# A change to a kernel

A Trainium2 kernel in Tile for eight cores. Each change is traced through the code before it is run; then its result is given, and at the end why.

## The inputs

From the reference program:

~~~python
D_MODEL = 1024
BATCH = 1
SEQ = 1024
DEPTH = 1
CTX_LEN = 256
GRID_W = 64
FOURIER_GROUPS = 4
FOURIER_GROUP_DIM = 128
FOURIER_WIDTH = FOURIER_GROUPS * FOURIER_GROUP_DIM
MLA_HEADS = 8
QK_NOPE_DIM = 64
QK_ROPE_DIM = 32
V_HEAD_DIM = 64
Q_LORA_RANK = 256
KV_LORA_RANK = 128
MIX_WIDTH = FOURIER_WIDTH + MLA_HEADS * V_HEAD_DIM
KV_COL = FOURIER_WIDTH + Q_LORA_RANK
IN_WIDTH = FOURIER_WIDTH + Q_LORA_RANK + KV_LORA_RANK + QK_ROPE_DIM
D_FF = -(-8 * D_MODEL // (3 * 256)) * 256
ROPE_BASE = 10000.0
NORM_EPS = 1e-6
Q_BLOCK = 128
kernel_name = "hybrid_fnet_mla_dit_block"
_drawn_inputs = setup_float32
def setup_float32(seed: int = 0) -> dict:
    key = jax.random.key(0)
    ks = jax.random.split(key, 20)
    f32 = jnp.float32
    def w(k, shape, fan_in):
        return jax.random.normal(k, shape, f32) * fan_in ** -0.5
    def gain(k, shape):
        return 1.0 + 0.1 * jax.random.normal(k, shape, f32)
    return {
        "x": jax.random.normal(ks[0], (BATCH, SEQ, D_MODEL), f32),
        "c": jax.random.normal(ks[1], (BATCH, D_MODEL), f32),
        "ctx": jax.random.normal(ks[2], (BATCH, CTX_LEN, D_MODEL), f32),
        "c_ctx": jax.random.normal(ks[3], (D_MODEL,), f32),
        "w_ada": w(ks[4], (DEPTH, D_MODEL, 6 * D_MODEL), D_MODEL),
        "b_ada": 0.02 * jax.random.normal(ks[5], (DEPTH, 6 * D_MODEL), f32),
        "g_pre_mix": gain(ks[6], (DEPTH, D_MODEL)),
        "g_post_mix": gain(ks[7], (DEPTH, D_MODEL)),
        "g_pre_ffn": gain(ks[8], (DEPTH, D_MODEL)),
        "g_post_ffn": gain(ks[9], (DEPTH, D_MODEL)),
        "w_in": w(ks[10], (DEPTH, D_MODEL, IN_WIDTH), D_MODEL),
        "g_q_a": gain(ks[11], (DEPTH, Q_LORA_RANK)),
        "w_q_b": w(ks[12], (DEPTH, Q_LORA_RANK, MLA_HEADS * (QK_NOPE_DIM + QK_ROPE_DIM)), Q_LORA_RANK),
        "g_kv_a": gain(ks[13], (DEPTH, KV_LORA_RANK)),
        "w_kv_b": w(ks[14], (DEPTH, KV_LORA_RANK, MLA_HEADS * (QK_NOPE_DIM + V_HEAD_DIM)), KV_LORA_RANK),
        "w_fourier": w(ks[15], (DEPTH, FOURIER_GROUPS, FOURIER_GROUP_DIM, FOURIER_GROUP_DIM), FOURIER_GROUP_DIM),
        "w_out": w(ks[16], (DEPTH, MIX_WIDTH, D_MODEL), MIX_WIDTH),
        "w_gate": w(ks[17], (DEPTH, D_MODEL, D_FF), D_MODEL),
        "w_up": w(ks[18], (DEPTH, D_MODEL, D_FF), D_MODEL),
        "w_down": w(ks[19], (DEPTH, D_FF, D_MODEL), D_FF),
    }
def setup_float32(seed=0):
    import zlib
    import numpy as np
    out = dict(_drawn_inputs(seed))
    spreads = {}
    factors = {'ctx': 4.186, 'g_q_a': 8.0}
    for name, (base, spread) in spreads.items():
        noise = np.random.default_rng([zlib.crc32(name.encode()), seed]).standard_normal(out[name].shape)
        drawn = base * np.exp(spread * noise) if base else spread * noise
        out[name] = __import__('jax').numpy.asarray(drawn.astype(out[name].dtype))
    for name, factor in factors.items():
        out[name] = (out[name] * factor).astype(out[name].dtype)
    return out
def setup_inputs():
    return {k: jnp.asarray(v).astype(jnp.bfloat16) for k, v in setup_float32(0).items()}
~~~

## The kernel

This version passes the check below.

~~~python
import math
from contextlib import ExitStack
import numpy as np
import ml_dtypes
import concourse.bass as bass
from concourse import mybir
from concourse.libnrt import PhysicalAddress, get_dma_mask_from_physical, logical_to_physical_core_id
BF = mybir.dt.bfloat16
F32 = mybir.dt.float32
ACT = mybir.ActivationFunctionType
ALU = mybir.AluOpType
AX = mybir.AxisListType
ALL = ("core_a", "core_b", "hbm")
RG = [list(range(8))]
EPS = 1e-6
T, D, F = 1024, 1024, 2816
KT = 8
NF = F // 256
def input_shard_spec():
    return {
        "x": (None, ALL, None),
        "c": (None, ALL),
        "c_ctx": (ALL,),
        "w_ada": (None, ALL, None),
        "ctx": (None, ALL, None),
        "w_kv_b": (None, None, ALL),
        "w_gate": (None, None, "hbm"),
        "w_up": (None, None, "hbm"),
        "w_down": (None, "hbm", None),
    }
def _tables():
    bf = ml_dtypes.bfloat16
    t = np.arange(T)
    ang = 2 * np.pi * ((t[:, None] * t[None, :]) % T) / T
    cs = np.cos(ang) / math.sqrt(T)
    sn = np.sin(ang) / math.sqrt(T)
    dft = np.zeros((8, 128, 4, 2, 2, 64), np.float32)
    for r in range(8):
        for k in range(4):
            for par in range(2):
                tau = slice(r * 128 + par, (r + 1) * 128, 2)
                dft[r, :, k, par, 0] = cs[k * 128:(k + 1) * 128, tau]
                dft[r, :, k, par, 1] = sn[k * 128:(k + 1) * 128, tau]
    c = np.arange(128)
    ac = 2 * np.pi * ((c[:, None] * c[None, :]) % 128) / 128
    cdft = np.concatenate([np.cos(ac), -np.sin(ac)], axis=1) / math.sqrt(128)
    half = 8
    inv = 10000.0 ** (-np.arange(half, dtype=np.float64) / half)
    row, col = t // 64, t % 64
    ar, acol = row[:, None] * inv[None], col[:, None] * inv[None]
    cos32 = np.concatenate([np.cos(ar), np.cos(ar), np.cos(acol), np.cos(acol)], 1)
    sin32 = np.concatenate([-np.sin(ar), np.sin(ar), -np.sin(acol), np.sin(acol)], 1)
    rope = np.concatenate([cos32, sin32], 1).reshape(8, 128, 64).astype(np.float32)
    ident = np.eye(128, dtype=np.float32)
    idd = np.zeros((128, 32), np.float32)
    idd[np.arange(64), np.arange(64) % 32] = 1.0
    consts = np.concatenate([ident, -ident, cdft, idd], axis=1)
    return (dft.reshape(8, 128, 1024).astype(bf), consts.astype(bf), rope)
def _phys(arm, r):
    return logical_to_physical_core_id(arm.logical - arm.logical % 8 + r, arm.node_id_4, trn_type="TRN2")
def _route(arm, r):
    ph = _phys(arm, r)
    pa = PhysicalAddress.from_phys(ph)
    return dict(pid=pa.pnc, routing_id=pa.rid, dma_engine_mask=get_dma_mask_from_physical(arm.pa.phys, ph))
def _engines(arm, src, dst):
    return bin(get_dma_mask_from_physical(_phys(arm, src), _phys(arm, dst))).count("1")
def kernel(tc, ins, outs):
    nc = tc.nc
    out = outs[0]
    V, S, G, P, SY = nc.vector, nc.scalar, nc.gpsimd, nc.tensor, nc.sync
    ET = mybir.EngineType
    dft_np, const_np, rope_np = _tables()
    dft_d = nc.inline_tensor(dft_np, name="dft_tab")
    const_d = nc.inline_tensor(const_np, name="const_tab")
    rope_d = nc.inline_tensor(rope_np, name="rope_tab")
    stack = ExitStack()
    sp = stack.enter_context(tc.sbuf_pool(name="sb", bufs=1))
    ps = stack.enter_context(tc.psum_pool(name="ps", bufs=1))
    def sb(shape, dt, name, **k):
        return sp.tile(shape, dt, name=name, **k)
    def psB(name, dt=F32):
        return ps.tile([128, 512 if dt == F32 else 1024], dt, name=name, tag="B", bufs=8)
    def flat(ap):
        return ap.rearrange("p a b -> p (a b)")
    cin = sb([128, 2], BF, "cin")
    rowsB = sb([59, 128], BF, "rowsB")
    rowsC = sb([24, 128], BF, "rowsC")
    consts = sb([128, 544], BF, "consts")
    ident, nident, cdft, idd = consts[:, 0:128], consts[:, 128:256], consts[:, 256:512], consts[0:64, 512:544]
    x_sb = sb([128, D], BF, "x_sb")
    ctx_sb = sb([64, D], BF, "ctx_sb")
    a1 = sb([128, 2048], BF, "a1", tag="tmp")
    a2 = sb([128, 4096], BF, "a2", tag="w8a")
    w_qkv = [sb([128, 4, 416], BF, f"w_qkv{i}") for i in range(2)]
    w_u = sb([128, KT, 512], BF, "w_u", tag="w8b")
    wq = sb([128, 2, 768], BF, "wq")
    wkv = sb([128, 128], BF, "wkv")
    rope = sb([128, 64], F32, "rope")
    dft = sb([128, 4, 256], BF, "dft")
    wf = sb([128, 4, 128], BF, "wf")
    wout = [sb([128, 4, D], BF, f"wout{i}") for i in range(2)]
    GCH = [(0, 4), (4, 4), (8, 3)]
    gate = [sb([128, KT, n * 128], BF, f"gate{f}") for f, n in GCH]
    up = [sb([128, KT, n * 128], BF, f"up{f}") for f, n in GCH]
    DCH = [(0, 4), (4, 4), (8, 3)]
    modall = sb([128, 9, 32], F32, "modall")
    kvT = sb([128, 8, 160], BF, "kvT")
    K = sb([128, 1280], BF, "K")
    Q = sb([128, T], BF, "Q")
    U = sb([128, 8, 512], BF, "U")
    m8 = sb([128, 9, 32], F32, "m8")
    attn = sb([128, 8, 64], BF, "attn")
    h2P = sb([128, KT, 128], BF, "h2P")
    yrecv = sb([128, D], BF, "yrecv")
    o_all = sb([128, 7, D], BF, "o_all")
    st = sb([128, 32], F32, "st")
    cols = sb([128, 83], F32, "cols")
    Vt = sb([128, 10, 65], BF, "Vt")
    mhalf = sb([128, 1], F32, "mhalf")
    phalf = sb([128, 1], F32, "phalf")
    wz = sb([128, 512], BF, "wz")
    ones = sb([128, 1], BF, "ones")
    V.memset(wz[:], 0.0)
    V.memset(st[:], 1.0)
    G.memset(mhalf[:], -0.5)
    G.memset(phalf[:], 0.5)
    G.memset(ones[:], 1.0)
    G.memset(Vt[:, :, 64:65], 1.0)
    G.memset(K[96:128, :], 0.0)
    G.memset(K[96:97, :], 1.0)
    G.memset(Q[96:128, :], 0.0)
    stack.enter_context(tc.manual_schedule(engines=None))
    w_ada, b_ada = ins["w_ada"], ins["b_ada"]
    wi = ins["w_in"][0].rearrange("(k p) c -> p k c", p=128)
    def rows(eng, dst, r0, n, src):
        eng.dma_start(out=dst[r0:r0 + n, :], in_=src.rearrange("(k p) -> k p", p=128))
    th = sb([128, 2], F32, "th")
    SY.dma_start(out=cin[:, 0:1], in_=ins["c"][0].rearrange("(p o) -> p o", o=1))
    S.dma_start(out=cin[:, 1:2], in_=ins["c_ctx"].rearrange("(p o) -> p o", o=1))
    SY.dma_start(out=a1[:], in_=w_ada[0, :, 0:2048])
    S.dma_start(out=x_sb[:], in_=ins["x"][0])
    S.activation(th[:], st[:, 30:32], ACT.Exp)
    rows(SY, rowsB, 0, 48, b_ada[0])
    rows(SY, rowsB, 48, 8, ins["g_pre_mix"][0])
    rows(SY, rowsB, 56, 1, ins["g_kv_a"][0])
    rows(SY, rowsB, 57, 2, ins["g_q_a"][0])
    for h in range(2):
        SY.dma_start(out=ctx_sb[32 * h:32 * h + 32, :], in_=ins["ctx"][0])
    SY.dma_start(out=consts[:], in_=const_d[:, :])
    SY.dma_start(out=w_qkv[0][:, 0:2, :], in_=wi[:, 0:2, 512:928])
    cc_stack = ExitStack()
    cc = cc_stack.enter_context(tc.collective(
        replica_groups=RG,
        shared_outs=[modall[:, 0:8, :], kvT[:], K[64:96, :], Q[0:96, :], U[:], m8[:, 0:8, :], attn[:], h2P[:], yrecv[:], o_all[:]],
        sems=14))
    (s_mod, s_kv, s_q, s_u, s_m8, s_at, s_h2, s_y, *s_o) = cc.sems
    def warm(n):
        pw = psB("pw")
        for _ in range(n):
            P.matmul(pw[:], lhsT=wz[:, 0:128], rhs=wz[:], start=True, stop=True)
    xh = sb([128, D], BF, "xh", tag="xh")
    ch = sb([64, D], BF, "ch")
    warm(8)
    S.activation(th[:], cin[:], ACT.Exp, scale=-1.0)
    V.tensor_scalar(th[:], th[:], 1.0, None, ALU.add)
    hc = sb([128, 2], F32, "hc")
    V.reciprocal(hc[:], th[:])
    sil = sb([128, 2], BF, "sil")
    V.tensor_tensor(sil[:], hc[:], cin[:], ALU.mult)
    pm1 = psB("pm1")
    for j in range(16):
        P.matmul(pm1[:, j * 2:j * 2 + 2], lhsT=a1[:, j * 128:(j + 1) * 128], rhs=sil[:], start=True, stop=True)
    mod1 = sb([128, 32], F32, "mod1")
    V.tensor_copy(mod1[:], pm1[:, 0:32])
    S.copy(w_qkv[0][0:1, 2, 0:1], mod1[0:1, 0:1])
    i_mod = cc.remote_dma_broadcast_einops(modall[:, 0:8, :], mod1[:], remote_sem=s_mod, repeat="R p c -> S p R c")
    warm(4)
    prB = psB("prB", BF)
    P.transpose(prB[:, 0:59], rowsB[:], ident[0:59, 0:59])
    warm(4)
    V.tensor_tensor_reduce(out=xh[:, 0:512], in0=x_sb[:, 0:512], in1=x_sb[:, 0:512], scale=1.0 / D, scalar=EPS, op0=ALU.mult,
                           op1=ALU.add, accum_out=st[:, 0:1])
    S.activation(xh[:, 512:1024], x_sb[:, 512:1024], ACT.Square, scale=D ** -0.5, accum_out=st[:, 10:11])
    G.tensor_scalar(st[:, 0:1], st[:, 0:1], st[:, 10:11], None, ALU.add)
    G.tensor_tensor(st[:, 1:2], st[:, 0:1], mhalf[:], ALU.pow)
    V.tensor_copy(cols[:, 0:59], prB[:, 0:59])
    g_pre, g_kv, g_q = cols[:, 48:56], cols[:, 56:57], cols[:, 57:59]
    V.tensor_copy(modall[:, 8, :].rearrange("p (j c) -> p j c", c=2), cols[:, 0:16].unsqueeze(2).to_broadcast([128, 16, 2]))
    V.tensor_tensor_reduce(out=ch[:, 0:256], in0=ctx_sb[:, 0:256], in1=ctx_sb[:, 0:256], scale=1.0 / D, scalar=EPS, op0=ALU.mult,
                           op1=ALU.add, accum_out=st[0:64, 2:3])
    SY.dma_start(out=w_qkv[0][:, 2:4, :], in_=wi[:, 2:4, 512:928])
    for h in range(2):
        SY.dma_start(out=w_qkv[1][:, 2 * h:2 * h + 2, :], in_=wi[:, 4 + 2 * h:6 + 2 * h, 512:928])
    pid = SY.partition_id()
    SY.dma_start(out=rope[:], in_=rope_d[bass.ds(pid, 1), :, :].rearrange("o p c -> p (o c)"))
    SY.dma_start(out=wq[:], in_=ins["w_q_b"][0].rearrange("(k p) c -> p k c", p=128))
    SY.dma_start(out=wkv[:], in_=ins["w_kv_b"][0])
    for h in range(2):
        SY.dma_start(out=w_u[:, 4 * h:4 * h + 4, :], in_=wi[:, 4 * h:4 * h + 4, 0:512])
    SY.dma_start(out=a2[:, 0:1024], in_=w_ada[0, :, 2048:3072])
    rows(SY, rowsC, 0, 8, ins["g_pre_ffn"][0])
    rows(SY, rowsC, 8, 8, ins["g_post_mix"][0])
    rows(SY, rowsC, 16, 8, ins["g_post_ffn"][0])
    S.activation(ch[:, 256:1024], ctx_sb[:, 256:1024], ACT.Square, scale=D ** -0.5, accum_out=st[0:64, 11:12])
    G.tensor_scalar(st[0:64, 3:4], st[0:64, 2:3], st[0:64, 11:12], None, ALU.add)
    G.tensor_tensor(st[0:64, 3:4], st[0:64, 3:4], mhalf[0:64, :], ALU.pow)
    V.tensor_scalar(xh[:, 0:512], x_sb[:, 0:512], st[:, 1:2], None, ALU.mult)
    S.activation(xh[:, 512:1024], x_sb[:, 512:1024], ACT.Copy, scale=st[:, 1:2])
    xT = sb([128, KT, 128], BF, "xT", tag="xT")
    cT = sb([128, KT, 32], BF, "cT")
    pxt = [psB("pxt", BF) for _ in range(2)]
    for k in range(8):
        P.transpose(pxt[k // 4][:, (k % 4) * 128:(k % 4 + 1) * 128], xh[:, k * 128:(k + 1) * 128], ident)
    S.copy(flat(xT[:, 0:4, :]), pxt[0][:, 0:512])
    warm(1)
    cc.wait_inc(s_mod, i_mod, acquire=[modall[:, 0:8, :]])
    mods = sb([128, 16, 2], F32, "mods")
    V.tensor_reduce(flat(mods[:]), modall[:].rearrange("p r c -> p c r"), AX.X, ALU.add)
    Ac = sb([128, 8, 2], F32, "Ac")
    V.scalar_tensor_tensor(Ac[:], mods[:, 8:16, :], 1.0, g_pre.unsqueeze(2).to_broadcast([128, 8, 2]), ALU.add, ALU.mult)
    V.tensor_copy(flat(xT[:, 4:8, :]), pxt[1][:, 0:512])
    dc = sb([64, 32], BF, "dc")
    dcf = sb([64, 32], F32, "dcf")
    G.tensor_scalar(dcf[:], idd, st[0:64, 3:4], None, ALU.mult)
    G.tensor_copy(dc[:], dcf[:])
    G.tensor_tensor(dc[32:64, :], dcf[32:64, :], dc[32:64, :], ALU.subtract)
    hT = sb([128, KT, 128], BF, "hT", tag="hT")
    hcT = sb([128, KT, 32], BF, "hcT")
    hcf = sb([128, KT, 32], F32, "hcf")
    HORD = (3, 0, 4, 1, 5, 6, 2, 7)
    for k in HORD:
        if k < 3:
            S.activation(hT[:, k, :], xT[:, k, :], ACT.Identity, bias=mods[:, k, 0:1], scale=Ac[:, k, 0:1])
        else:
            V.tensor_scalar(hT[:, k, :], xT[:, k, :], Ac[:, k, 0:1], mods[:, k, 0:1], ALU.mult, ALU.add)
    pct, pkv, pkc, pqa = psB("pct"), psB("pkv"), psB("pkc"), [psB("pqa") for _ in range(2)]
    for n, k in enumerate(HORD):
        if n == 2:
            for k2 in range(KT):
                P.matmul(pct[:, k2 * 32:(k2 + 1) * 32], lhsT=ctx_sb[:, k2 * 128:(k2 + 1) * 128], rhs=dc[:], start=True, stop=True)
        w = w_qkv[k // 4][:, k % 4, :]
        P.matmul(pkv[:, 0:160], lhsT=hT[:, k, :], rhs=w[:, 256:416], start=(n == 0), stop=(n == 7))
        for c in range(2):
            P.matmul(pqa[c][:, 0:128], lhsT=w[:, c * 128:(c + 1) * 128], rhs=hT[:, k, :], start=(n == 0), stop=(n == 7))
    S.copy(flat(cT[:]), pct[:, 0:256])
    KS = [slice(4 * h, 4 * h + 4) for h in range(2)]
    for ks in KS:
        V.tensor_tensor(hcf[:, ks, :], cT[:, ks, :], Ac[:, ks, 1:2].to_broadcast([128, 4, 32]), ALU.mult)
    for ks in KS:
        V.tensor_tensor(hcT[:, ks, :], hcf[:, ks, :], mods[:, ks, 1:2].to_broadcast([128, 4, 32]), ALU.add)
    for k in range(8):
        P.matmul(pkc[0:32, 0:160], lhsT=hcT[:, k, :], rhs=w_qkv[k // 4][:, k % 4, 256:416], start=(k == 0), stop=(k == KT - 1))
    kvn = sb([128, 160], BF, "kvn")
    kvc = sb([32, 160], BF, "kvc")
    qaT = sb([128, 2, 128], BF, "qaT")
    sqq = sb([128, 2, 128], BF, "sqq")
    jq = sb([128, 512], F32, "jq", tag="jq")
    S.activation(jq[:, 0:128], pkv[:, 0:128], ACT.Square, scale=128 ** -0.5, accum_out=st[:, 4:5])
    V.tensor_scalar(qaT[:, 0, :], pqa[0][:, 0:128], g_q[:, 0:1], None, ALU.mult)
    V.tensor_scalar(qaT[:, 1, :], pqa[1][:, 0:128], g_q[:, 1:2], None, ALU.mult)
    S.activation(sqq[:, 0, :], pqa[0][:, 0:128], ACT.Square)
    S.activation(sqq[:, 1, :], pqa[1][:, 0:128], ACT.Square)
    S.activation(jq[0:32, 128:256], pkc[0:32, 0:128], ACT.Square, scale=128 ** -0.5, accum_out=st[0:32, 5:6])
    S.copy(kvc[:, 128:160], pkc[0:32, 128:160])
    G.tensor_scalar(st[:, 6:7], st[:, 4:5], EPS, None, ALU.add)
    G.tensor_tensor(st[:, 6:7], st[:, 6:7], mhalf[:], ALU.pow)
    cosb, sinb = rope[:, 0:32], rope[:, 32:64]
    t1 = sb([128, 32], F32, "t1")
    t2 = sb([128, 2, 2, 8], F32, "t2")
    kr4 = pkv[:, 128:160].rearrange("p (a h e) -> p a h e", a=2, h=2)
    sn4 = sinb.rearrange("p (a h e) -> p a h e", a=2, h=2)
    V.tensor_tensor(t1[:], pkv[:, 128:160], cosb, ALU.mult)
    V.tensor_tensor(t2[:, :, 0, :], kr4[:, :, 1, :], sn4[:, :, 0, :], ALU.mult)
    V.tensor_tensor(t2[:, :, 1, :], kr4[:, :, 0, :], sn4[:, :, 1, :], ALU.mult)
    V.tensor_tensor(kvn[:, 128:160], t1[:], t2[:].rearrange("p a h e -> p (a h e)"), ALU.add)
    S.activation(kvn[:, 0:128], pkv[:, 0:128], ACT.Copy, scale=st[:, 6:7])
    mine_kv = sb([128, 160], BF, "mine_kv")
    mine_kr = sb([96, 160], BF, "mine_kr")
    wq3 = wq[:].rearrange("p k (h c) -> p k h c", c=96)
    pqr, pss, pt, ptr, pqn = psB("pqr"), psB("pss"), psB("pt", BF), psB("ptr", BF), psB("pqn")
    for k in range(2):
        P.matmul(pqr[:, 0:256], lhsT=qaT[:, k, :], rhs=wq3[:, k, :, 64:96], start=(k == 0), stop=(k == 1))
    for c in range(2):
        P.matmul(pss[:, 0:1], lhsT=sqq[:, c, :], rhs=ones[:], start=(c == 0), stop=(c == 1))
    P.transpose(ptr[64:96, 0:128], kvn[:, 128:160], ident)
    P.transpose(ptr[64:96, 128:160], kvc[:, 128:160], ident[0:32, 0:32])
    S.copy(mine_kr[64:96, :], ptr[64:96, 0:160])
    V.tensor_scalar(st[0:32, 7:8], st[0:32, 5:6], EPS, None, ALU.add)
    G.tensor_tensor(st[0:32, 7:8], st[0:32, 7:8], mhalf[0:32, :], ALU.pow)
    S.activation(kvc[:, 0:128], pkc[0:32, 0:128], ACT.Copy, scale=st[0:32, 7:8])
    for k in range(2):
        P.matmul(pqn[:], lhsT=qaT[:, k, :], rhs=wq3[:, k, :, 0:64], start=(k == 0), stop=(k == 1))
    P.transpose(pt[:, 0:128], kvn[:, 0:128], ident)
    P.transpose(pt[:, 128:160], kvc[:, 0:128], ident[0:32, 0:32])
    qs = sb([128, 8, 96], BF, "qs")
    qt1 = sb([128, 8, 32], F32, "qt1")
    qt2 = sb([128, 8, 2, 2, 8], F32, "qt2")
    qs1 = sb([128, 8, 32], F32, "qs1")
    rq = st[:, 9:10]
    pr3 = pqr[:, 0:256].rearrange("p (h c) -> p h c", c=32)
    V.tensor_scalar(st[:, 8:9], pss[:, 0:1], 1.0 / 256, EPS, ALU.mult, ALU.add)
    G.tensor_tensor(st[:, 9:10], st[:, 8:9], mhalf[:], ALU.pow)
    V.tensor_tensor(qt1[:], pr3, rope[:, 0:32].unsqueeze(1).to_broadcast([128, 8, 32]), ALU.mult)
    sn5 = rope[:, 32:64].rearrange("p (a b e) -> p a b e", a=2, b=2)
    q5 = pr3.rearrange("p h (a b e) -> p h a b e", a=2, b=2)
    for b in range(2):
        V.tensor_tensor(qt2[:, :, :, b, :], q5[:, :, :, 1 - b, :],
                        sn5[:, :, b, :].unsqueeze(1).to_broadcast([128, 8, 2, 8]), ALU.mult)
    V.tensor_tensor(qs1[:], qt1[:], qt2[:].rearrange("p h a b e -> p h (a b e)"), ALU.add)
    V.tensor_scalar(mine_kv[:], pt[:, 0:160], g_kv, None, ALU.mult)
    V.tensor_scalar(qs[:, :, 64:96], qs1[:], rq, None, ALU.mult)
    S.activation(qs[:, :, 0:64], pqn[:].rearrange("p (h c) -> p h c", c=64), ACT.Copy, scale=rq)
    i_kv = cc.remote_dma_broadcast_einops(K[64:96, :].rearrange("p (r c) -> p r c", r=8), mine_kr[64:96, :],
                                          remote_sem=s_kv, repeat="R p c -> S p R c")
    i_kv += cc.remote_dma_broadcast_einops(kvT[:], mine_kv[:], remote_sem=s_kv, repeat="R p c -> S p R c")
    pu = psB("pu")
    def u_mm(ks):
        for k in ks:
            P.matmul(pu[:], lhsT=hT[:, k, :], rhs=w_u[:, k, :], start=(k == 0), stop=(k == KT - 1))
    u_mm(range(3))
    mine_q = sb([96, 8, 128], BF, "mine_q")
    for h0, nh, eng in ((0, 3, V.tensor_copy), (3, 3, S.copy), (6, 2, V.tensor_copy)):
        pqt = psB("pqt", BF)
        for h in range(nh):
            P.transpose(pqt[0:96, h * 128:(h + 1) * 128], qs[:, h0 + h, :], ident)
        eng(flat(mine_q[:, h0:h0 + nh, :]), pqt[0:96, 0:nh * 128])
    u_mm(range(3, 8))
    i_q = cc.remote_dma_broadcast_einops(Q[0:96, :].rearrange("p (r c) -> p r c", r=8), mine_q[:],
                                         remote_sem=s_q, rearrange="R p S c -> S p R c")
    wo = ins["w_out"][0].rearrange("(k p) c -> p k c", p=128)
    wg = ins["w_gate"][0].rearrange("(k p) c -> p k c", p=128)
    wu = ins["w_up"][0].rearrange("(k p) c -> p k c", p=128)
    wd = ins["w_down"][0].rearrange("(k p) c -> p k c", p=128)
    def load_gu(i):
        f, n = GCH[i]
        SY.dma_start(out=gate[i][:], in_=wg[:, :, f * 128:(f + n) * 128])
        SY.dma_start(out=up[i][:], in_=wu[:, :, f * 128:(f + n) * 128])
    G.tensor_copy(wf[0:1, 0, 0:1], mine_q[0:1, 7, 0:1])
    G.tensor_copy(m8[:, 8, :], cols[:, 16:48])
    G.tensor_scalar(m8[:, 8, 16:24], m8[:, 8, 16:24], 1.0, None, ALU.add)
    SY.dma_start(out=wf[:], in_=ins["w_fourier"][0].rearrange("g c d -> c g d"))
    SY.dma_start(out=a2[:, 1024:4096], in_=w_ada[0, :, 3072:6144])
    mine_u = sb([128, 512], BF, "mine_u")
    S.copy(mine_u[:], pu[:])
    i_u = cc.remote_dma_broadcast_einops(U[:], mine_u[:], remote_sem=s_u, repeat="R p c -> S p R c")
    S.copy(dft[0:1, 0, 0:1], mine_u[0:1, 0:1])
    SY.dma_start(out=dft[:], in_=dft_d[bass.ds(pid, 1), :, :].rearrange("o p (k c) -> p (o k) c", c=256))
    SY.dma_start(out=wout[0][:], in_=wo[:, 0:4, :])
    cc.wait_inc(s_kv, i_kv, acquire=[kvT[:], K[64:96, :]])
    kflat = flat(kvT[:])
    pka, pkb, pkc2 = psB("pka"), psB("pkb"), psB("pkc2")
    for pk_, o, n in ((pka, 0, 512), (pkb, 512, 512), (pkc2, 1024, 256)):
        P.matmul(pk_[0:64, 0:n], lhsT=wkv[:, 0:64], rhs=kflat[:, o:o + n], start=True, stop=True)
    V.tensor_copy(K[0:64, 0:64], pka[0:64, 0:64])
    V.tensor_copy(K[0:64, 64:512], pka[0:64, 64:512])
    S.copy(K[0:64, 512:1024], pkb[0:64, :])
    S.copy(K[0:64, 1024:1280], pkc2[0:64, 0:256])
    mdft = sb([128, 4, 256], BF, "mdft")
    fA = sb([128, 4, 256], BF, "fA")
    mixT = sb([128, KT, 128], BF, "mixT")
    f_evac = []
    def f_weights(g2):
        pmc = psB("pmc")[:, 0:512]
        for gg in range(2):
            for q in range(2):
                P.matmul(pmc[:, gg * 256 + q * 128:gg * 256 + (q + 1) * 128], lhsT=cdft[:, q * 128:(q + 1) * 128],
                         rhs=wf[:, g2 * 2 + gg, :], start=True, stop=True)
        f_evac.append((mdft[:, g2 * 2:g2 * 2 + 2, :], pmc))
    pfs = {}
    fs = sb([128, 2, 4, 512], BF, "fs", tag="w8b")
    def f_fold(par, r):
        V.tensor_tensor(fs[:, par, r, :], U[:, r, :], U[:, r + 4, :], (ALU.add, ALU.subtract)[par])
    def f_copy(g):
        V.tensor_copy(fA[:, g, :].rearrange("p (q i par) -> p par q i", q=2, par=2),
                      pfs[g][:, 0:256].rearrange("p (par q i) -> p par q i", q=2, par=2))
    def f_time(g):
        pfs[g] = psB("pf")
        for par in range(2):
            for r in range(4):
                P.matmul(pfs[g][:, par * 128:(par + 1) * 128], lhsT=fs[:, par, r, g * 128:(g + 1) * 128],
                         rhs=dft[:, r, par * 128:(par + 1) * 128], start=(r == 0), stop=(r == 3))
    def f_chan(h):
        pf2 = psB("pf2")
        for g in range(2 * h, 2 * h + 2):
            for q in range(2):
                P.matmul(pf2[:, (g % 2) * 128:(g % 2 + 1) * 128], lhsT=mdft[:, g, q * 128:(q + 1) * 128],
                         rhs=fA[:, g, q * 128:(q + 1) * 128], start=(q == 0), stop=(q == 1))
        (S.copy, V.tensor_copy)[h](flat(mixT[:, 2 * h:2 * h + 2, :]), pf2[:, 0:256])
    cc.wait_inc(s_q, i_q, acquire=[Q[0:96, :]])
    sc = (64 + 32) ** -0.5
    mxb = sb([128, 8], BF, "mxb")
    rec = sb([128, 8], F32, "rec")
    mine_at = sb([128, 8, 64], BF, "mine_at")
    SHIFT, SAFE, NQ = 72.0, 146.0, T
    ksq = sb([96, 1280], BF, "ksq")
    qsq = sb([96, T], BF, "qsq")
    G.tensor_tensor(ksq[:], K[0:96, :], K[0:96, :], ALU.mult)
    G.tensor_tensor(qsq[:], Q[0:96, :], Q[0:96, :], ALU.mult)
    def sub_max(g):
        psub = psB("psub")
        for i in range(4):
            P.matmul(psub[:, i * 64:(i + 1) * 64], lhsT=Q[:, (4 * g + i) * 128:(4 * g + i + 1) * 128], rhs=K[:, 0:64],
                     start=True, stop=True)
        V.tensor_reduce(mxb[:, 4 * g:4 * g + 4], psub[:, 0:256].rearrange("p (t c) -> p t c", t=4), AX.X, ALU.max)
    def sub_row(g):
        for h in range(2):
            pmr = psB("pmr")
            for i in range(2):
                t = 4 * g + 2 * h + i
                P.matmul(pmr[96:128, i * 128:(i + 1) * 128], lhsT=mxb[:, t:t + 1].to_broadcast([128, 32]), rhs=nident,
                         start=True, stop=True, tile_position=(0, 96))
            o = g * 512 + h * 256
            if h or g:
                V.tensor_scalar(Q[96:128, o:o + 256], pmr[96:128, 0:256], -SHIFT / sc, None, ALU.add)
            else:
                S.activation(Q[96:128, o:o + 256], pmr[96:128, 0:256], ACT.Copy, bias=-SHIFT / sc)
    Gm = sb([128, D], BF, "Gm")
    Gf = sb([128, D], BF, "Gf")
    HS = [slice(n * 512, (n + 1) * 512) for n in range(2)]
    def g_mm(i, n):
        pg = psB("pg")
        for b in range(4):
            j = i * 4 + n * 4 + b
            P.matmul(pg[:, b * 128:(b + 1) * 128], lhsT=gcol[:, j:j + 1].to_broadcast([128, 128]), rhs=ident, start=True, stop=True)
        return pg
    fpos, fpes = {}, {}
    def fast_st(g, j):
        pst = psB("pst")
        P.matmul(pst[:], lhsT=K[:, j * 128:(j + 1) * 128], rhs=Q[:, g * 512:(g + 1) * 512], start=True, stop=True)
        pe = sb([128, 512], BF, "pexp", bufs=6)
        S.activation(pe[:], pst[:], ACT.Exp, scale=sc)
        fpes[(g, j)] = pe
    def fast_pv(g, j):
        if j == 0:
            fpos[g] = psB("po")
        for i in range(4):
            P.matmul(fpos[g][:, i * 65:(i + 1) * 65], lhsT=fpes[(g, j)][:, i * 128:(i + 1) * 128], rhs=Vt[:, j, :],
                     start=(j == 0 and i == 0), stop=(j == 9), skip_group_check=True)
    def fast_finish(g):
        po3 = fpos[g][:, 0:260].rearrange("p (h c) -> p h c", c=65)
        V.reciprocal(rec[:, 4 * g:4 * g + 4], po3[:, :, 64])
        V.tensor_tensor(mine_at[:, 4 * g:4 * g + 4, :], po3[:, :, 0:64],
                        rec[:, 4 * g:4 * g + 4].unsqueeze(2).to_broadcast([128, 4, 64]), ALU.mult)
    def fast(g, seq):
        for it in seq.split():
            (fast_st if it[0] == "J" else fast_pv)(g, int(it[1]))
    sub_max(0)
    sub_max(1)
    pv = [psB("pv0"), psB("pv1")]
    for j in range(10):
        P.matmul(pv[j // 8][:, (j % 8) * 64:(j % 8 + 1) * 64], lhsT=kflat[:, j * 128:(j + 1) * 128], rhs=wkv[:, 64:128],
                 start=(j % 8 == 0), stop=True, skip_group_check=True)
    S.copy(Vt[:, 0:8, 0:64], pv[0][:].rearrange("p (j c) -> p j c", c=64))
    S.copy(Vt[:, 8:10, 0:64], pv[1][:, 0:128].rearrange("p (j c) -> p j c", c=64))
    pm2 = psB("pm2")
    for j in range(8):
        P.matmul(pm2[:, j:j + 1], lhsT=a2[:, j * 128:(j + 1) * 128], rhs=sil[:, 0:1], start=True, stop=True)
    mod2 = sb([128, 32], F32, "mod2")
    sub_row(0)
    sub_row(1)
    V.tensor_copy(mod2[:, 0:8], pm2[:, 0:8])
    fast(0, "J0 J1")
    f_weights(0)
    f_weights(1)
    for dst, src in f_evac:
        V.tensor_copy(flat(dst), src[:])
    fast(0, "J2 J3 P0 J4 P1 J5 P2 J6 P3")
    fast(0, "J7 P4 J8 P5")
    prC = psB("prC", BF)
    P.transpose(prC[:, 0:24], rowsC[:], ident[0:24, 0:24])
    V.tensor_copy(cols[:, 59:83], prC[:, 0:24])
    g_pf, g_pm, g_po = (cols[:, 59 + 8 * i:67 + 8 * i] for i in range(3))
    pn = psB("pn")
    for j in range(10):
        P.matmul(pn[:, j:j + 1], lhsT=ksq[:, j * 128:(j + 1) * 128], rhs=ones[0:96, :], start=True, stop=True)
    for t in range(8):
        P.matmul(pn[:, 16 + t:17 + t], lhsT=qsq[:, t * 128:(t + 1) * 128], rhs=ones[0:96, :], start=True, stop=True)
    kx = sb([128, 1], BF, "kx")
    kmax = sb([128, 1], F32, "kmax")
    w1 = sb([128, 8], F32, "w1")
    w2 = sb([128, 8], F32, "w2")
    okb = sb([128, 2, 8], F32, "okb")
    cnt = sb([128, 1], F32, "cnt")
    cntb = sb([128, 1], BF, "cntb")
    flag = sb([1, 1], mybir.dt.int32, "flag")
    V.tensor_reduce(kmax[:], pn[:, 0:10], AX.X, ALU.max)
    V.tensor_scalar(kx[:], kmax[:], 1.02, None, ALU.mult)
    V.tensor_scalar(w1[:], mxb[:], SAFE / sc, None, ALU.add)
    V.tensor_tensor(w2[:], w1[:], w1[:], ALU.mult)
    V.tensor_scalar(okb[:, 0, :], w1[:], 0.0, None, ALU.is_ge)
    fast(0, "J9 P6")
    fast(1, "J0")
    fast(0, "P7")
    pk = psB("pk")
    P.matmul(pk[:, 0:128], lhsT=kx[:].to_broadcast([128, 128]), rhs=ident, start=True, stop=True)
    V.tensor_reduce(kmax[:], pk[:, 0:128], AX.X, ALU.max)
    V.tensor_scalar(w1[:], pn[:, 16:24], kmax[:], None, ALU.mult)
    V.tensor_tensor(okb[:, 1, :], w1[:], w2[:], ALU.is_le)
    V.tensor_tensor(w1[:], okb[:, 0, :], okb[:, 1, :], ALU.mult)
    V.tensor_reduce(cnt[:], w1[:], AX.X, ALU.add)
    V.tensor_copy(cntb[:], cnt[:])
    fast(1, "J1")
    fast(0, "P8")
    fast(1, "J2")
    fast(0, "P9")
    fast_finish(0)
    fast(1, "J3 P0")
    pm2b = psB("pm2b")
    for j in range(24):
        P.matmul(pm2b[:, j:j + 1], lhsT=a2[:, 1024 + j * 128:1152 + j * 128], rhs=sil[:, 0:1], start=True, stop=True)
    V.tensor_copy(mod2[:, 8:32], pm2b[:, 0:24])
    i_m8 = cc.remote_dma_broadcast_einops(m8[:, 0:8, :], mod2[:], remote_sem=s_m8, repeat="R p c -> S p R c")
    S.copy(wout[1][0:1, 0, 0:1], mod2[0:1, 0:1])
    SY.dma_start(out=wout[1][:], in_=wo[:, 4:8, :])
    pc = psB("pc")
    P.matmul(pc[0:1, 0:1], lhsT=cntb[:], rhs=ones[:], start=True, stop=True)
    V.tensor_copy(flag[:], pc[0:1, 0:1])
    cc.wait_inc(s_u, i_u, acquire=[U[:]])
    for i in range(6):
        f_fold(i % 2, i // 2)
    cc.wait_inc(s_m8, i_m8, acquire=[m8[:, 0:8, :]])
    mods2 = sb([128, 32], F32, "mods2")
    V.tensor_reduce(mods2[:], m8[:].rearrange("p r c -> p c r"), AX.X, ALU.add)
    gcol = sb([128, 16], BF, "gcol")
    G.tensor_tensor(gcol[:, 0:8], mods2[:, 0:8], g_pm, ALU.mult)
    G.tensor_tensor(gcol[:, 8:16], mods2[:, 24:32], g_po, ALU.mult)
    Bf = mods2[:, 8:16]
    Af = sb([128, 8], F32, "Af")
    G.tensor_tensor(Af[:], mods2[:, 16:24], g_pf, ALU.mult)
    for i in range(6, 8):
        f_fold(i % 2, i // 2)
    fast(1, "J4 P1 J5 P2 J6 P3")
    fast(1, "J7 P4")
    fast(1, "J8 P5 J9 P6 P7")
    pgm = [g_mm(0, 0)]
    fast(1, "P8")
    pgm.append(g_mm(0, 1))
    fast(1, "P9")
    fast_finish(1)
    for n in range(2):
        S.copy(Gm[:, HS[n]], pgm[n][:])
    okv = nc.values_load(flag[0:1, 0:1], min_val=0, max_val=1024)
    for g in range(4):
        f_time(g)
    with tc.If(okv < NQ):
        mxs = sb([128, 2, 3], F32, "mxs")
        fb = [psB("fb") for _ in range(4)]
        with tc.For_i(0, 4) as g:
            qg = bass.ds(g * 256, 256)
            for t in range(2):
                qq = Q[0:96, bass.ds(g * 256 + t * 128, 128)]
                for i, (o, n) in enumerate(((0, 512), (512, 512), (1024, 256))):
                    P.matmul(fb[i][:, 0:n], lhsT=qq, rhs=K[0:96, o:o + n], start=True, stop=True)
                    V.tensor_reduce(mxs[:, t, i:i + 1], fb[i][:, 0:n], AX.X, ALU.max)
            V.tensor_reduce(mxb[:, 0:2], mxs[:], AX.X, ALU.max)
            for t in range(2):
                P.matmul(fb[2][96:128, t * 128:(t + 1) * 128], lhsT=mxb[:, t:t + 1].to_broadcast([128, 32]), rhs=nident,
                         start=True, stop=True, tile_position=(0, 96))
            S.copy(Q[96:128, qg], fb[2][96:128, 0:256])
            for j in range(10):
                P.matmul(fb[j % 2][:, 0:256], lhsT=K[:, j * 128:(j + 1) * 128], rhs=Q[:, qg], start=True, stop=True)
                pe = sb([128, 512], BF, "pexp", bufs=6)
                S.activation(pe[:, 0:256], fb[j % 2][:, 0:256], ACT.Exp, scale=sc)
                for i in range(2):
                    P.matmul(fb[3][:, i * 65:(i + 1) * 65], lhsT=pe[:, i * 128:(i + 1) * 128], rhs=Vt[:, j, :],
                             start=(j == 0 and i == 0), stop=(j == 9), skip_group_check=True)
            po3 = fb[3][:, 0:130].rearrange("p (h c) -> p h c", c=65)
            V.reciprocal(rec[:, 0:2], po3[:, :, 64])
            V.tensor_tensor(mine_at[:, bass.ds(g * 2, 2), :], po3[:, :, 0:64],
                            rec[:, 0:2].unsqueeze(2).to_broadcast([128, 2, 64]), ALU.mult)
    i_at = cc.remote_dma_broadcast_einops(attn[:], mine_at[:], remote_sem=s_at, rearrange="R p S c -> S p R c")
    S.copy(gate[0][0:1, 0, 0:1], mine_at[0:1, 7, 0:1])
    for i in (0, 1):
        load_gu(i)
    for g in range(4):
        f_copy(g)
    f_chan(0)
    cc.wait_inc(s_at, i_at, acquire=[attn[:]])
    for h in range(2):
        pat = psB("pat", BF)
        for i in range(2):
            P.transpose(pat[:, i * 128:(i + 1) * 128], flat(attn[:, 4 * h + 2 * i:4 * h + 2 * i + 2, :]), ident)
        V.tensor_copy(flat(mixT[:, 4 + 2 * h:6 + 2 * h, :]), pat[:, 0:256])
    f_chan(1)
    x1 = sb([128, D], F32, "x1")
    ygb = sb([128, 2 * D], BF, "ygb", tag="tmp")
    xh2 = sb([128, D], BF, "xh2", tag="xh")
    jk = sb([128, 512], F32, "jk", tag="jq")
    jq2 = sb([128, 320], BF, "jq2")
    sm = sb([128, 20], F32, "sm")
    YS = [slice(a, b) for a, b in ((0, 320), (320, 640), (640, 896), (896, 1024))]
    ss, ca, sh, wc, qv, rm, fl = (sm[:, i:i + 1] for i in range(12, 19))
    def sc_(i):
        return sm[:, i:i + 1]
    for n in range(4):
        w = YS[n].stop - YS[n].start
        py = psB("py")[:, 0:w]
        for k in (4, 5, 6, 7, 0, 1, 2, 3):
            P.matmul(py, lhsT=mixT[:, k, :], rhs=wout[k // 4][:, k % 4, YS[n]], start=(k == 4), stop=(k == 3))
        def yg_sq(m):
            wm = YS[m].stop - YS[m].start
            S.activation(jq2[:, 0:wm], ygb[:, YS[m]], ACT.Square, scale=D ** -0.5, accum_out=sc_(4 + m))
        def yg_x(m):
            V.tensor_tensor_reduce(out=xh2[:, YS[m]], in0=ygb[:, YS[m]], in1=x_sb[:, YS[m]], scale=2.0 / D,
                                   scalar=sc_(7 + m) if m else 0.0, op0=ALU.mult, op1=ALU.add, accum_out=sc_(8 + m))
        def y_sq():
            S.activation(jk[:, 0:w], py, ACT.Square, scale=D ** -0.5, accum_out=sc_(n))
        if n > 1:
            y_sq()
        V.tensor_tensor(ygb[:, YS[n]], py, Gm[:, YS[n]], ALU.mult)
        if n < 2:
            y_sq()
            yg_x(n)
        if n == 0:
            yg_sq(0)
        if n == 1:
            G.tensor_scalar(ss, sc_(0), EPS, sc_(1), ALU.add, ALU.add)
        if n > 1:
            G.tensor_scalar(ss, sc_(n), ss, None, ALU.add)
    yg_x(2)
    V.tensor_scalar(wc, ss, st[:, 0:1], None, ALU.mult)
    V.tensor_scalar(fl, ss, EPS, None, ALU.mult)
    yg_x(3)
    for n in range(1, 4):
        yg_sq(n)
    G.tensor_tensor(sh, ss, phalf[:], ALU.pow)
    G.tensor_scalar(qv, sh, sc_(11), wc, ALU.mult, ALU.add)
    V.tensor_reduce(ca, sm[:, 4:8], AX.X, ALU.add)
    G.tensor_scalar(qv, qv, ca, fl, ALU.add, ALU.max)
    G.tensor_tensor(qv, qv, mhalf[:], ALU.pow)
    G.tensor_tensor(rm, ss, mhalf[:], ALU.pow)
    warm(4)
    pgf = [g_mm(2, 0), g_mm(2, 1)]
    warm(5)
    xy = sb([128, D], BF, "xy", tag="xh")
    for n in range(2):
        V.scalar_tensor_tensor(xy[:, HS[n]], x_sb[:, HS[n]], sh, ygb[:, HS[n]], ALU.mult, ALU.add)
    dy = sb([128, 128], BF, "dy")
    V.tensor_scalar(dy[:], ident, qv, None, ALU.mult)
    h2T = sb([128, KT, 128], BF, "h2T", tag="hT")
    KORD = (0, 2, 1, 3, 4, 5, 6, 7)
    for b in range(4):
        px2 = psB("px2")
        for n in range(2):
            k = 2 * b + n
            ck = slice(k * 128, (k + 1) * 128)
            P.matmul(px2[:, n * 128:(n + 1) * 128], lhsT=xy[:, ck], rhs=dy[:], start=True, stop=True)
        for n in range(2):
            k = 2 * b + n
            src = px2[:, n * 128:(n + 1) * 128]
            if k in (2, 3, 6):
                S.activation(h2T[:, k, :], src, ACT.Identity, bias=Bf[:, k:k + 1], scale=Af[:, k:k + 1])
            else:
                V.tensor_scalar(h2T[:, k, :], src, Af[:, k:k + 1], Bf[:, k:k + 1], ALU.mult, ALU.add)
    V.tensor_copy(Gf[:, HS[0]], pgf[0][:])
    S.copy(Gf[:, HS[1]], pgf[1][:])
    for n in range(2):
        V.scalar_tensor_tensor(x1[:, HS[n]], ygb[:, HS[n]], rm, x_sb[:, HS[n]], ALU.mult, ALU.add)
    for arm in tc.SwitchCoreId([ET.Pool], n=128):
        cc.remote_dma(h2P[:], h2T[:], remote_sem=s_h2, **_route(arm, (arm.logical % 8) ^ 1))
    cc.wait_inc(s_h2, 16, acquire=[h2P[:]])
    down = [sb([128, n, D], BF, f"down{f}", tag=tg) for (f, n), tg in zip(DCH, ("w8a", "w8b", "w6"))]
    S.copy(gate[2][0:1, 0, 0:1], h2T[0:1, 7, 0:1])
    load_gu(2)
    for i, (f, n) in enumerate(DCH):
        SY.dma_start(out=down[i][:], in_=wd[:, f:f + n, :])
    hm = sb([128, 2, NF, 128], BF, "hm")
    def gu(t, f0, n):
        src = (h2T, h2P)[t]
        pg_, pu_ = psB("pg_"), psB("pu_")
        for dst, w in ((pg_, gate), (pu_, up)):
            for i in range(n):
                f = f0 + i
                for k in KORD:
                    P.matmul(dst[:, i * 128:(i + 1) * 128], lhsT=w[f // 4][:, k, (f % 4) * 128:(f % 4 + 1) * 128],
                             rhs=src[:, k, :], start=(k == 0), stop=(k == 7))
        gu_out(t, f0, n, pg_, pu_)
    def gu_out(t, f0, n, pg_, pu_):
        sg = sb([128, 512], F32, "sg", bufs=2)
        S.activation(sg[:, 0:n * 128], pg_[:, 0:n * 128], ACT.Silu)
        V.tensor_tensor(flat(hm[:, t, f0:f0 + n, :]), sg[:, 0:n * 128], pu_[:, 0:n * 128], ALU.mult)
    pg0, pu0 = psB("pg0"), psB("pu0")
    for n, k in enumerate(KORD):
        for dst, w in ((pg0, gate), (pu0, up)):
            for i in range(4):
                P.matmul(dst[:, i * 128:(i + 1) * 128], lhsT=w[0][:, k, i * 128:(i + 1) * 128], rhs=h2T[:, k, :],
                         start=(n == 0 and i == 0), stop=(n == 7), skip_group_check=True)
    gu_out(0, 0, 4, pg0, pu0)
    gu(1, 0, 4)
    gu(1, 4, 4)
    gu(1, 8, 3)
    gu(0, 4, 4)
    def dn(t, py_, n):
        for f in range(NF):
            P.matmul(py_[:, 0:512], lhsT=hm[:, t, f, :], rhs=down[f // 4][:, f % 4, HS[n]],
                     start=(f == 0), stop=(f == NF - 1 and t == 1))
    ysend = sb([128, D], BF, "ysend", tag="xT")
    for n in range(2):
        pyp = psB("pyp")
        dn(1, pyp, n)
        (V.tensor_copy, S.copy)[n](ysend[:, HS[n]], pyp[:, 0:512])
    gu(0, 8, 3)
    for arm in tc.SwitchCoreId([ET.Pool], n=128):
        cc.remote_dma(yrecv[:], ysend[:], remote_sem=s_y, **_route(arm, (arm.logical % 8) ^ 1))
    cc.wait_inc(s_y, 16, acquire=[yrecv[:]])
    yg2 = sb([128, D], F32, "yg2", tag="tmp")
    rf = st[:, 26:27]
    py2 = [psB("py2") for _ in range(4)]
    def dn_own(n, w):
        for f in range(NF):
            P.matmul(py2[n][:, 0:w.stop - w.start], lhsT=hm[:, 0, f, :], rhs=down[f // 4][:, f % 4, w], start=(f == 0), stop=(f == NF - 1 and n < 2))
        if n == 2:
            P.matmul(py2[n][:, 0:w.stop - w.start], lhsT=ident, rhs=yrecv[:, w], start=False, stop=True)
    def f_sq(n, w):
        c = w.stop - w.start
        S.activation(jk[:, 0:c], py2[n][:, 0:c], ACT.Square, scale=D ** -0.5, accum_out=st[:, 24 + 2 * n:25 + 2 * n])
    def f_gain(n, w):
        V.tensor_tensor(yg2[:, w], py2[n][:, 0:w.stop - w.start], Gf[:, w], ALU.mult)
    FW = [slice(0, 512), slice(512, 832), slice(832, 1024)]
    z = sb([128, 512], F32, "z")
    for n in range(2):
        w = FW[n]
        c = w.stop - w.start
        dn_own(n, w)
        V.tensor_tensor(z[:, 0:c], py2[n][:, 0:c], yrecv[:, w], ALU.add)
        S.activation(jk[:, 0:c], z[:, 0:c], ACT.Square, scale=D ** -0.5, accum_out=st[:, 24 + 2 * n:25 + 2 * n])
        V.tensor_tensor(yg2[:, w], z[:, 0:c], Gf[:, w], ALU.mult)
    G.tensor_scalar(rf, st[:, 26:27], EPS, st[:, 24:25], ALU.add, ALU.add)
    dn_own(2, FW[2])
    f_sq(2, FW[2])
    f_gain(2, FW[2])
    G.tensor_scalar(rf, st[:, 28:29], rf, None, ALU.add)
    G.tensor_tensor(rf, rf, mhalf[:], ALU.pow)
    OW = [slice(0, 256), slice(256, 1024)]
    o_sb = [sb([128, w.stop - w.start], BF, f"o_sb{n}") for n, w in enumerate(OW)]
    groups = (((1, 2, 3), (4, 5, 6, 7)), ((1, 2, 4), (3, 5), (6,), (7,)))
    osems = (s_o[0:2], s_o[2:6])
    for n, w in enumerate(OW):
        V.scalar_tensor_tensor(o_sb[n][:], yg2[:, w], rf, x1[:, w], ALU.mult, ALU.add)
    o3 = out[0].rearrange("(r p) f -> p r f", p=128)
    for arm in tc.SwitchCoreId([ET.Pool, ET.SP], n=128):
        me = arm.logical % 8
        for n, hs in enumerate(OW):
            if me:
                (sem,) = [q for q, g in zip(osems[n], groups[n]) if me in g]
                cc.remote_dma(o_all[:, me - 1, hs], o_sb[n][:], remote_sem=sem, **_route(arm, 0))
            else:
                SY.dma_start(out=out[0, 0:128, hs], in_=o_sb[n][:])
        if me == 0:
            for n, hs in enumerate(OW):
                for sem, g in zip(osems[n], groups[n]):
                    cc.wait_inc(sem, sum(_engines(arm, r, 0) for r in g), acquire=[o_all[:, r - 1, hs] for r in g])
                    runs = []
                    for r in g:
                        if runs and runs[-1][1] == r:
                            runs[-1][1] = r + 1
                        else:
                            runs.append([r, r + 1])
                    for a, b in runs:
                        SY.dma_start(out=o3[:, a:b, hs], in_=o_all[:, a - 1:b - 1, hs])
    cc_stack.close()
    stack.close()
~~~

## The check

Each version is built for the chip and then run in the instruction-level simulator with its race detector on. The run must end, and the outputs must be finite and agree with the reference within bounds. A version can fail by a data race, a semaphore race, a deadlock, NaN or inf, wrong values, a read of memory that it has not written, or a refusal by the build. The simulator fills memory that was never written with NaN and refuses most reads of bytes that still belong to an earlier tile. Tile gives a tile its slot at its first write; tiles of one tag take their slots in the order in which the code first writes them, while other ready work may be reordered; a deadlock over slots is found when the kernel is built.

## Change 1, to the kernel above

~~~diff
--- before.py
+++ after.py
@@ -144,8 +144,7 @@
     rows(SY, rowsB, 48, 8, ins["g_pre_mix"][0])
     rows(SY, rowsB, 56, 1, ins["g_kv_a"][0])
     rows(SY, rowsB, 57, 2, ins["g_q_a"][0])
-    for h in range(2):
-        SY.dma_start(out=ctx_sb[32 * h:32 * h + 32, :], in_=ins["ctx"][0])
+    SY.dma_start(out=ctx_sb[:].rearrange("(a p) f -> a p f", a=2), in_=ins["ctx"][0].unsqueeze(0).to_broadcast([2, 32, D]))
     SY.dma_start(out=consts[:], in_=const_d[:, :])
     SY.dma_start(out=w_qkv[0][:, 0:2, :], in_=wi[:, 0:2, 512:928])
     cc_stack = ExitStack()
@@ -286,7 +285,8 @@
     P.transpose(ptr[64:96, 128:160], kvc[:, 128:160], ident[0:32, 0:32])
     S.copy(mine_kr[64:96, :], ptr[64:96, 0:160])
     V.tensor_scalar(st[0:32, 7:8], st[0:32, 5:6], EPS, None, ALU.add)
-    G.tensor_tensor(st[0:32, 7:8], st[0:32, 7:8], mhalf[0:32, :], ALU.pow)
+    V.tensor_scalar(st[:, 8:9], pss[:, 0:1], 1.0 / 256, EPS, ALU.mult, ALU.add)
+    G.tensor_tensor(st[:, 7:9], st[:, 7:9], mhalf[:].to_broadcast([128, 2]), ALU.pow)
     S.activation(kvc[:, 0:128], pkc[0:32, 0:128], ACT.Copy, scale=st[0:32, 7:8])
     for k in range(2):
         P.matmul(pqn[:], lhsT=qaT[:, k, :], rhs=wq3[:, k, :, 0:64], start=(k == 0), stop=(k == 1))
@@ -296,10 +296,8 @@
     qt1 = sb([128, 8, 32], F32, "qt1")
     qt2 = sb([128, 8, 2, 2, 8], F32, "qt2")
     qs1 = sb([128, 8, 32], F32, "qs1")
-    rq = st[:, 9:10]
+    rq = st[:, 8:9]
     pr3 = pqr[:, 0:256].rearrange("p (h c) -> p h c", c=32)
-    V.tensor_scalar(st[:, 8:9], pss[:, 0:1], 1.0 / 256, EPS, ALU.mult, ALU.add)
-    G.tensor_tensor(st[:, 9:10], st[:, 8:9], mhalf[:], ALU.pow)
     V.tensor_tensor(qt1[:], pr3, rope[:, 0:32].unsqueeze(1).to_broadcast([128, 8, 32]), ALU.mult)
     sn5 = rope[:, 32:64].rearrange("p (a b e) -> p a b e", a=2, b=2)
     q5 = pr3.rearrange("p h (a b e) -> p h a b e", a=2, b=2)
@@ -307,8 +305,8 @@
         V.tensor_tensor(qt2[:, :, :, b, :], q5[:, :, :, 1 - b, :],
                         sn5[:, :, b, :].unsqueeze(1).to_broadcast([128, 8, 2, 8]), ALU.mult)
     V.tensor_tensor(qs1[:], qt1[:], qt2[:].rearrange("p h a b e -> p h (a b e)"), ALU.add)
+    V.tensor_scalar(qs[:, :, 64:96], qs1[:], rq, None, ALU.mult)
     V.tensor_scalar(mine_kv[:], pt[:, 0:160], g_kv, None, ALU.mult)
-    V.tensor_scalar(qs[:, :, 64:96], qs1[:], rq, None, ALU.mult)
     S.activation(qs[:, :, 0:64], pqn[:].rearrange("p (h c) -> p h c", c=64), ACT.Copy, scale=rq)
     i_kv = cc.remote_dma_broadcast_einops(K[64:96, :].rearrange("p (r c) -> p r c", r=8), mine_kr[64:96, :],
                                           remote_sem=s_kv, repeat="R p c -> S p R c")
@@ -317,14 +315,14 @@
     def u_mm(ks):
         for k in ks:
             P.matmul(pu[:], lhsT=hT[:, k, :], rhs=w_u[:, k, :], start=(k == 0), stop=(k == KT - 1))
-    u_mm(range(3))
+    u_mm(range(2))
     mine_q = sb([96, 8, 128], BF, "mine_q")
     for h0, nh, eng in ((0, 3, V.tensor_copy), (3, 3, S.copy), (6, 2, V.tensor_copy)):
         pqt = psB("pqt", BF)
         for h in range(nh):
             P.transpose(pqt[0:96, h * 128:(h + 1) * 128], qs[:, h0 + h, :], ident)
         eng(flat(mine_q[:, h0:h0 + nh, :]), pqt[0:96, 0:nh * 128])
-    u_mm(range(3, 8))
+    u_mm(range(2, 8))
     i_q = cc.remote_dma_broadcast_einops(Q[0:96, :].rearrange("p (r c) -> p r c", r=8), mine_q[:],
                                          remote_sem=s_q, rearrange="R p S c -> S p R c")
     wo = ins["w_out"][0].rearrange("(k p) c -> p k c", p=128)
~~~

### Trace

1. The diff, hunk by hunk.
 - Hunk 1: two loads of `ctx_sb[32h:32h+32, :]` become one DMA. Its destination is `ctx_sb` viewed as [2, 32, 1024], its source `ctx` with a step-0 leading dim of 2.
 - Hunk 2: the `pss` evacuation into `st[:, 8:9]` moves up, and one GpSimd pow covers `st[:, 7:9]` on 128 partitions.
 - Hunk 3: `rq` becomes `st[:, 8:9]`; the old pair of lines is removed.
 - Hunk 4: the `qs` rope write moves ahead of `mine_kv` on VectorE.
 - Hunk 5: `u_mm` is split 2/6 instead of 3/5.

2. Hunk 1, shapes. `ctx` is sharded eight ways on its row axis, 256/8 = 32 rows. The source is [[0,2],[1024,32],[1,1024]], and a source may repeat. The destination names 2·32·1024 = 65536 elements, each once in flat terms, so counts agree.

3. Hunk 1, addressing. `ctx_sb[:].rearrange("(a p) f -> a p f", a=2)` gives the destination dims [32 rows, 2], [1 row, 32], [1, 1024]. Dim 0 steps 32 partitions; dim 1 steps one whole partition and is not the leading dim. Can dim 1 move to another partition? The Trainium skill's page "DMA: Bandwidth & Descriptors" describes this shape, an SBUF view such as `(k p) f -> p k f` whose non-leading dim steps partitions: it builds and runs, but the partition comes from dim 0 only and later steps are applied inside that partition's row. The source pair [0,2],[1024,32] does not fold. The stated exemption is a destination walked through a DGE shape register; nothing printed asks for one.

4. Trips by hand under that rule. For a=0, p=0, the row lands at partition 0, bytes 0 to 2047 of `ctx_sb`. For a=0, p=1, it lands in partition 0 at 2048 bytes past the start, outside the tensor's 2 KiB row. For p=16 the offset is 32768 bytes; for p=31 it is 63488. For a=1 the same happens in partition 32. Partitions 1–31 and 33–63 get nothing, and about 62 KiB of the tiles after `ctx_sb` in partitions 0 and 32 are overwritten.

5. Does another line write those partitions? No other write to `ctx_sb` is printed. The first reader is `V.tensor_tensor_reduce(... in0=ctx_sb[:, 0:256] ...)` over 64 partitions, then the `ACT.Square`, then the `pct` matmuls with `lhsT=ctx_sb[...]`. The first of these reads 62 partitions that were never written. The page says the form builds, so a refusal is not its reading; a simulator that addresses flat would hide the fault.

6. Hunk 2, operands. `st[:, 7:9]` on 128 partitions includes column 7 of partitions 32–127. `V.memset(st[:], 1.0)` writes all 32 columns first, and 1 to the power -0.5 is finite. GpSimd operands `st` and `mhalf` are SBUF. VectorE reads `pss` from PSUM as its only tensor input. `pss` is written by the two `P.matmul(pss[:, 0:1]...)` before `ptr` is written, so the VectorE read has a producer ahead. `kvc` still scales by `st[0:32, 7:8]` after the pow. This closes.

7. Hunk 3. Readers of `rq` are `qs[:, :, 64:96]` and the ACT `qs[:, :, 0:64]`; both come after the pow and read column 8, which the pow overwrites in place with the reciprocal root. No remaining line reads `st[:, 9:10]`; later columns are 10, 11, 24, 26 and 28. The value is unchanged.

8. Could hunks 2 to 4 make a cycle? The pow now also waits on `st[0:32, 5:6]`, from the ACT square of `pkc`. That square is before it in ACT order and needs only earlier matmuls. VectorE's `qs` write waits on GpSimd's pow, whose `st` inputs are earlier VectorE writes. `mine_kv` waits on `pt` transposes, which wait on `kvc` and not on `qs`. No cycle.

9. Hunk 5. `range(2)` then `range(2, 8)` covers k = 0..7 once, with `start` at 0 and `stop` at 7 in `pu`'s own bank. The interposed `pqt` transposes use other slots of tag "B", and first-write order (pu, then three pqt) is unchanged. Closed.

10. Forecast. Hunks 2 to 5 close. The one fault is the `ctx_sb` destination: by the stated addressing most of its partitions stay unwritten, and the mean-square reads them first. Overwriting of neighbours in partitions 0 and 32 is second. The likeliest first report is a read of unwritten memory. The doubt left is whether the check follows the chip's addressing or the flat one, under which everything else passes.

Verdict before the run: it reads memory that it has not written, or goes out of bounds (chance of passing: 40 in 100).

### Result

The version read memory that it had not written, or went out of bounds.

~~~text
concourse.bass_interp.WorkerFailure: Worker process crashed during simulation: 1 (exit code 1), 2 (exit code 1), 3 (exit code 1), 4 (exit code 1), 5 (exit code 1), 6 (exit code 1), 7 (exit code 1), 8 (exit code 1)
Worker 1 raised ValueError: ctx_sb_105: access pattern [[32768, 2], [1, 32768]] at element offset 0, with 2-byte elements, spans bytes [0, 65536) of each partition, counted from the tensor's first byte there, but the tensor's bytes there are [0, 2048). On trn2 a run past the end does not wrap into the next partition: it lands on whatever is allocated after the tensor in the same one. Keep the access inside the tensor, or allocate one tensor that covers the whole range
(The other workers' errors are in this exception's `raised`, and on stderr.)
~~~

## Trying a fix

Steps 3 and 4 found it: the `ctx_sb` view steps partitions in a later dim. The message's `[[32768, 2], [1, 32768]]` is that view merged, 65536 bytes against a 2048-byte row. The 64 rows need partition-leading destinations; two copies supply them.

~~~diff
--- before.py
+++ after.py
@@ -145,5 +145,6 @@
     rows(SY, rowsB, 56, 1, ins["g_kv_a"][0])
     rows(SY, rowsB, 57, 2, ins["g_q_a"][0])
-    SY.dma_start(out=ctx_sb[:].rearrange("(a p) f -> a p f", a=2), in_=ins["ctx"][0].unsqueeze(0).to_broadcast([2, 32, D]))
+    for h in range(2):
+        SY.dma_start(out=ctx_sb[32 * h:32 * h + 32, :], in_=ins["ctx"][0])
     SY.dma_start(out=consts[:], in_=const_d[:, :])
     SY.dma_start(out=w_qkv[0][:, 0:2, :], in_=wi[:, 0:2, 512:928])
~~~

Each copy now takes its 32 partitions from dim 0 and stays inside 2048 bytes per row, so all 64 rows are written before their readers. No tile or space is added. The joint pow, the move of `rq` to column 8, the VectorE reorder and the 2/6 split stay and have not yet run: columns 7 and 8 are initialised, and no wait cycle shows. A hidden fault there is the small risk left. Chance of passing: 94 in 100.

The patched version passed the check.

The run confirms that the `ctx_sb` destination was the fault: with the two loads back, the check passes with hunks 2 to 5 in place, though no run tested any of those alone, and the patched version was not run on a chip. The patch cures the fault. It gives up the first hunk, the merging of two DMAs into one.

## Why change 1 failed

The deciding rule comes from two sources that agree. The Trainium skill's DMA page says that only dim 0 of an SBUF-side pattern chooses partitions, and the message says that a run past the tensor's end stays in the same partition. The skill measured both forms on trn2, a later dim stepping partitions and a run past the row's end. A chip would therefore be harmed: 62 of the 64 partitions left unloaded, neighbours overwritten (not run). Before the change, each load's 32-row slice led with its partitions.

The trace in hindsight. The verdict named the right class of failure, and step 3 decided it. Step 4's offsets recount correctly: row 31 starts at 63488 and ends at 65536, the bound printed.

Step 10 is false in its order: "The likeliest first report is a read of unwritten memory", with overwriting second. The DMA's span past the tensor was reported first, before any reader.

Step 7's "later columns are 10, 11, 24, 26 and 28" omits 30 and 31, read as `st[:, 30:32]`; its finding about column 9 stands. Step 8 says the square of `pkc` is before the pow "in ACT order", but the pow runs on GpSimd; in ACT order the square precedes the scaled write of `kvc[:, 0:128]`, which reads the pow's result, so its finding of no cycle stands.

The result settles step 10's doubt: the check follows the chip's addressing. The patched version keeps hunks 2 to 5 and passes, which agrees with the closing of those hunks in steps 6 to 9.

To carry over. When a DMA reads or writes SBUF through a rearranged view, check that only dim 0 of the SBUF side steps partitions, and that the later dims together stay within one partition's bytes of the tensor. A destination walked through a DGE shape register may step partitions in later dims.
